# A change to a kernel

A Trainium2 kernel in Tile. Each change is traced through the code before it is run; then its result is given, and at the end why.

## The inputs

From the reference program:

~~~python
D_MODEL = 1024
BATCH = 1
SEQ = 512
DEPTH = 2
CHUNK = 64
SGU_GROUPS = 4
SGU_GROUP_DIM = 64
SGU_WIDTH = SGU_GROUPS * SGU_GROUP_DIM
SGU_BLOCK = 128
RET_HEADS = 4
RET_KDIM = 64
RET_VDIM = 64
POOL_WINDOWS = (2, 4, 8, 16)
POOL_GROUP_DIM = 64
POOL_WIDTH = 4 * POOL_GROUP_DIM
MLA_HEADS = 4
MLA_Q_RANK = 256
MLA_KV_RANK = 128
MLA_NOPE_DIM = 64
MLA_ROPE_DIM = 32
MLA_V_DIM = 64
Q_BLOCK = 128
ROPE_BASE = 10000.0
N_BRANCH = 4
BRANCH_WIDTH = 256
D_FF = 2816
PLE_DIM = 256
ALPHA = (2 * DEPTH) ** 0.25
BETA = (8 * DEPTH) ** -0.25
LN_EPS = 1e-5
RMS_EPS = 1e-6
GN_EPS = 1e-5
IN_SIZES = (SGU_WIDTH, SGU_WIDTH,
            RET_HEADS * RET_KDIM, RET_HEADS * RET_KDIM, RET_HEADS * RET_VDIM, RET_HEADS * RET_VDIM,
            POOL_WIDTH,
            MLA_Q_RANK, MLA_KV_RANK, MLA_ROPE_DIM,
            N_BRANCH * D_MODEL)
IN_COLS = sum(IN_SIZES)
kernel_name = 'hybrid_gated_streaming_block'
~~~

The reference program's inputs, by name, type and shape:

~~~text
x: float32 [1, 512, 1024]
p: float32 [2, 1, 512, 256]
positions: int32 [1, 512]
ffn1_up: float32 [2, 1024, 5632]
ffn1_down: float32 [2, 2816, 1024]
ln1_g: float32 [2, 1024]
ln1_b: float32 [2, 1024]
w_in: float32 [2, 1024, 6304]
sgu_ln_g: float32 [2, 256]
sgu_ln_b: float32 [2, 256]
sgu_w: float32 [2, 4, 128, 128]
sgu_b: float32 [2, 4, 128]
pool_w: float32 [2, 4, 64, 64]
pool_scale: float32 [2, 256]
mla_q_norm: float32 [2, 256]
mla_kv_norm: float32 [2, 128]
mla_w_uq: float32 [2, 256, 384]
mla_w_ukv: float32 [2, 128, 512]
w_branch: float32 [2, 4, 256, 1024]
w_out: float32 [2, 1024, 1024]
ln2_g: float32 [2, 1024]
ln2_b: float32 [2, 1024]
ffn2_up: float32 [2, 1024, 5632]
ffn2_down: float32 [2, 2816, 1024]
w_ple_gate: float32 [2, 1024, 1024]
w_ple: float32 [2, 256, 1024]
ln3_g: float32 [2, 1024]
ln3_b: float32 [2, 1024]
~~~

## The kernel

This version passes the check below. Parts that the changes do not touch are left out, as marked.

~~~python
import math
from contextlib import ExitStack
import numpy as np
import concourse.bass as bass
import concourse.tile as tile
from concourse import mybir
F32 = mybir.dt.float32
F32R = mybir.dt.float32r
I32 = mybir.dt.int32
AF = mybir.ActivationFunctionType
ALU = mybir.AluOpType
AX = mybir.AxisListType
PSUM = bass.MemoryType.PSUM
DRAM = bass.MemoryType.DRAM
P = 128
D = 1024
KD = D // P
SEQ = 512
NT = SEQ // P
# ... lines 20 to 26 stand in the diff
QSCALE = float(np.float32(96.0 ** -0.5))
class Chain:
    def __init__(self, gen):
        self.gen, self.ready, self.done = gen, 0.0, False
class Weave:
    def __init__(self):
        self.now, self.chains, self.depth = 0.0, [], 0
    def tick(self, us):
        self.now += us
        if self.depth == 0:
            for c in list(self.chains):
                if not c.done and c.ready <= self.now:
                    self.step(c)
    def step(self, c):
        self.depth += 1
        try:
            wait = next(c.gen)
            c.ready = self.now + wait
# ... lines 45 to 48 left out
    def spawn(self, gen):
        c = Chain(gen)
        self.chains.append(c)
        self.step(c)
        return c
    def need(self, *cs):
        for c in cs:
            while not c.done:
                self.now = max(self.now, c.ready)
                self.step(c)
class Trunk:
    def __init__(self, tc, ctx, t):
        self.tc, self.nc, self.t = tc, tc.nc, t
        pool = lambda *a, **k: ctx.enter_context(tc.tile_pool(*a, **k))
        self.const = pool(name="const", bufs=1)
        self.ring = pool(name="ring", bufs=1)
        self.small = pool(name="small", bufs=4)
        self.dram = pool(name="dram", bufs=1, space=DRAM)
        self.psum = pool(name="psum", bufs=8, space=PSUM)
        c = self.const
        self.xh = c.tile([P, KD, SEQ], F32R, tag="xh", name="xh")
        self.xl = c.tile([P, KD, SEQ], F32R, tag="xl", name="xl")
# ... lines 71 to 92 stand in the diff
        self.w.tick(max(ps.free_size() / 597.0, 0.212))
    def transpose(self, ps, src):
        self.nc.tensor.transpose(ps, src, self.ident)
        self.w.tick(0.107)
    def split(self, hi, lo, src):
        self.nc.scalar.copy(hi, src)
        self.nc.vector.tensor_tensor(lo, src, hi.bitcast(F32), op=ALU.subtract)
    def load(self, out, in_):
        self.nc.sync.dma_start(out=out, in_=in_)
    def rstd(self, var, eps, n, name):
        nc = self.nc
        r = self.small.tile([P, n], F32, tag="rs" + name, name="rs" + name)
        nc.vector.tensor_scalar(r, var, eps, None, op0=ALU.add)
# ... lines 106 to 123 stand in the diff
                self.nc.sync.dma_start(out=x[:, j, :], in_=self.t["xT"][:, 2 * kk + j, :])
                self.split(self.xh[:, 2 * kk + j, :], self.xl[:, 2 * kk + j, :], x[:, j, :])
            for q in range(1, 4):
                weight(q)
        for kk in range(KD // 2):
            for w, p in zip(ws, ps):
# ... lines 130 to 141 stand in the diff
        self.sin = c.tile([P, NT, NF], F32, tag="sin", name="sin")
        two_pi = 2.0 * math.pi
        def parts(v, n, bits):
            out = []
            for _ in range(n):
                m, e = math.frexp(v)
                q = math.trunc(m * 2 ** bits) / 2 ** bits * 2.0 ** e
                out.append(q)
                v -= q
            return out + [v]
        A, B, C = two_pi * 2048, two_pi, 65536.0
        a1, a2, a3 = parts(A, 2, 12)
        b1, b2, b3 = parts(B, 2, 12)
# ... lines 155 to 169 stand in the diff
                v.tensor_scalar(k, src, scale, magic, op0=ALU.mult, op1=ALU.add)
                v.tensor_scalar(k, k, -magic, None, op0=ALU.add)
            def add(x, k, c):
                v.scalar_tensor_tensor(x, k, c, x, op0=ALU.mult, op1=ALU.add)
            def turn(x):
                rnd(k, x, 1.0 / B)
                for c in (b1, b2, b3):
                    add(x, k, -c)
            rnd(m, r, 1.0 / C)
            add(r, m, -C)
            add(r, m, c1)
            rnd(k, r, 1.0 / A)
            add(r, k, -a1)
            add(r, k, -a2)
            v.tensor_scalar(e, k, a3, None, op0=ALU.mult)
# ... lines 185 to 194 left out
            v.tensor_tensor(r, r, s, op=ALU.add)
# ... lines 196 to 199 left out
            v.scalar_tensor_tensor(s, r, -1.0, r, op0=ALU.mult, op1=ALU.max)
            v.tensor_scalar(s, s, -1.0, 0.5 * math.pi, op0=ALU.mult, op1=ALU.add)
            nc.scalar.activation(self.cos, s, AF.Sin)
    def load_res(self, z, src):
        for i in range(NT):
            self.load(z[i], src[i])
    def load_gb(self, g, b, l, which):
        self.load(g, self.t[f"ln{which}_g"][l].partition_broadcast(P))
        self.load(b, self.t[f"ln{which}_b"][l].partition_broadcast(P))
    def stats(self, z, i, half):
# ... lines 210 to 216 stand in the diff
        r = self.rstd(mv[:, 1:2], 4e-5, 1, "ln")
        cols = [slice(j * 512, (j + 1) * 512) for j in range(2)]
        for c in cols:
            nc.vector.scalar_tensor_tensor(z[:, c], z[:, c], mv[:, 0:1], g[:, c], op0=ALU.subtract, op1=ALU.mult)
        for j, c in enumerate(cols):
            nc.vector.scalar_tensor_tensor(z[:, c], z[:, c], r[:, 0:1], b[:, c], op0=ALU.mult, op1=ALU.add)
            if last:
                nc.sync.dma_start(out=self.t["out"][i][:, c], in_=z[:, c])
        if last:
            return
        self.load(self.scratch[i], z)
        for j in range(2):
            yield 8.5 if j == 0 else 1.0
            ps = self.bank("lnT", [P, 4, P])
            for q in range(4):
                k = 4 * j + q
# ... lines 233 to 238 stand in the diff
    def up_mm(self, ps, w, c0, c1):
        for k in range(KD):
            s = slice(k * P, (k + 1) * P)
            self.mm3(ps[:, c0:c1], w[0][:, s], w[1][:, s], self.xh[:, k, c0:c1], self.xl[:, k, c0:c1],
# ... lines 243 to 337 stand in the diff
        pl = pp.tile([P, 2, SEQ], F32R, tag="pl", name="pl")
        self.load(ps_, self.t["pT"][l])
        self.split(ph, pl, ps_)
        return ph, pl
    def ple(self, l, z, pp, pt):
        nc, t = self.nc, self.t
        ph, pl = pt
        for half in range(2):
            wp = self.weights(t["wple"][l, half])
            pws = []
            for i in range(NT):
                s = slice(i * P, (i + 1) * P)
                pw = self.bank("pw")
                for k in range(2):
                    m = slice(k * 512, (k + 1) * 512)
                    self.mm3(pw, ph[:, k, s], pl[:, k, s], wp[0][:, m], wp[1][:, m], k == 0, k == 1)
                pws.append(pw)
            for i, pg in self.tok_proj("pg", t["wpg"][l, :, half], 512):
                tg = pp.tile([P, 512], F32, tag="tg", name="tg", bufs=2)
                nc.scalar.activation(tg, pg, AF.Tanh, scale=0.5)
                nc.vector.scalar_tensor_tensor(tg, tg, 1.0, pws[i], op0=ALU.add, op1=ALU.mult)
                zs = z[i][:, half * 512:(half + 1) * 512]
                nc.vector.scalar_tensor_tensor(zs, zs, ALPHA2, tg, op0=ALU.mult, op1=ALU.add)
    def tok_proj(self, name, src, n):
        ws = [self.weights(src[pr], 2 * n) for pr in range(4)]
# ... lines 363 to 371 left out
    def rope(self, o, x, i, half, col, pool, nh):
        c = self.cos[:, i, col:col + half].unsqueeze(1).to_broadcast([P, nh, half])
        s = self.sin[:, i, col:col + half].unsqueeze(1).to_broadcast([P, nh, half])
        tt = pool.tile([P, 2, nh, half], F32, tag="t2", name="rt", bufs=T2)
        t1, t2 = tt[:, 0], tt[:, 1]
        x1, x2, o1, o2 = x[:, :, :half], x[:, :, half:], o[:, :, :half], o[:, :, half:]
        v = self.nc.vector
        v.tensor_tensor(t1, x2, s, op=ALU.mult)
        v.tensor_tensor(t2, x1, s, op=ALU.mult)
        v.tensor_tensor(o1, x1, c, op=ALU.mult)
        v.tensor_tensor(o2, x2, c, op=ALU.mult)
        v.tensor_tensor(o1, o1, t1, op=ALU.subtract)
        v.tensor_tensor(o2, o2, t2, op=ALU.add)
    def to_feature(self, y, src, i):
        ps = self.bank("yT", [P, 2, P])
        for k in range(2):
            self.transpose(ps[:, k, :], src[:, k * P:(k + 1) * P])
        sl = (slice(None), slice(0, 2), slice(i * P, (i + 1) * P))
        self.split(y[0][sl], y[1][sl], ps)
# ... lines 391 to 397 stand in the diff
            def branch(b, y, final=None):
                for f in range(KD):
                    if f % 4 == 0:
                        wb = self.weights(t["wbr"][l, b, f // 4])
# ... lines 402 to 408 stand in the diff
                        m = slice((2 * (f % 4) + k) * P, (2 * (f % 4) + k + 1) * P)
                        self.mm3(ps, wb[0][:, m], wb[1][:, m], y[0][:, k, :], y[1][:, k, :], k == 0, k == 1)
                    if f not in accs:
# ... lines 412 to 418 stand in the diff
                        self.split(final[:, 0, f, :], final[:, 1, f, :], accs[f])
            with tc.tile_pool(name=f"chain{l}", bufs=1, reuse_waits="tile") as cp:
                y0, y2, y1 = pair(0), pair(2), pair(1)
                c0 = self.sgu(l, cp, y0)
                c2 = self.pooling(l, cp, y2)
                c1 = self.retention(l, cp, y1)
                need(*c2)
                branch(2, y2)
                need(c0)
                y3 = pair(3)
                c3 = self.mla(l, cp, y3)
                branch(0, y0)
                need(c1[0])
                need(*c1[1])
# ... lines 433 to 445 stand in the diff
                        for k in (2 * pr, 2 * pr + 1):
                            s, m = slice(i * P, (i + 1) * P), slice((k % 2) * 512, (k % 2 + 1) * 512)
                            self.mm3(ps[i], mg[:, 0, k, s], mg[:, 1, k, s], w[0][:, m], w[1][:, m],
                                     k == 0, k == KD - 1)
                    def add(i):
                        zs = z[i][:, half * 512:(half + 1) * 512]
                        nc.vector.scalar_tensor_tensor(zs, zs, ALPHA2, ps[i], op0=ALU.mult, op1=ALU.add)
                        self.stats(z[i], i, half)
                    late = range(4 - LATE, 4) if half else []
                    for pr in range(4 - len(late)):
                        w = self.weights(t["wo"][l, pr, half])
                        for i in range(NT):
                            mm(pr, w, i)
                    ws = {pr: self.weights(t["wo"][l, pr, half]) for pr in late}
                    if half:
                        self.ln = []
                    for i in range(NT):
                        for pr in late:
# ... lines 464 to 470 stand in the diff
        gn = cp.tile([P, 384], F32, tag="gn", name="gn")
        self.load(gn[:, :256], t["mla_q_norm"][l].partition_broadcast(P))
        self.load(gn[:, 256:], t["mla_kv_norm"][l].partition_broadcast(P))
        qT = cp.tile([P, 4, SEQ], F32, tag="big8", name="qT", bufs=3)
        kT = cp.tile([P, 4, SEQ], F32, tag="big8", name="kT", bufs=3)
        kpe = cp.tile([P, NT, 32], F32, tag="kpe", name="kpe")
        vs = cp.tile([P, NT, 4, 64], F32, tag="t4", name="vs", bufs=2)
        def heads(i, ps):
            s = slice(i * P, (i + 1) * P)
            ss = self.small.tile([P, 2], F32, tag="ss", name="ss")
            cn = cp.tile([P, 384], F32, tag="t2", name="cn", bufs=T2)
            nc.scalar.activation(cn[:, :256], ps[:, :256], AF.Square, accum_out=ss[:, 0:1])
            nc.scalar.activation(cn[:, 256:], ps[:, 256:384], AF.Square, accum_out=ss[:, 1:2])
            v.tensor_scalar(ss[:, 0:1], ss[:, 0:1], 1.0 / 256, None, op0=ALU.mult)
# ... lines 485 to 490 left out
            pt = self.bank("cT", [P, 3, P])
# ... lines 492 to 498 left out
            wq, wkv = up
# ... lines 500 to 516 left out
            for src, dst, sc in ((qs, qT, QSCALE), (ks, kT, 1.0)):
                pt = self.bank("qkT", [P, 4, P])
# ... lines 519 to 521 left out
        def finish(i, pv, sm):
            v.reciprocal(sm, sm)
            yt = cp.tile([P, 4, 64], F32, tag="t2", name="yt", bufs=T2)
            v.tensor_tensor(yt, pv, sm.unsqueeze(2).to_broadcast([P, 4, 64]), op=ALU.mult)
            yield 1.5
            self.to_feature(y, yt.rearrange("p h e -> p (h e)"), i)
        def attend(ready):
# ... lines 529 to 532 left out
            for step in range(len(items) + 2):
                if step < len(items):
# ... lines 535 to 545 left out
                    pr = cp.tile([P, SEQ], F32, tag="t2", name="pr", bufs=T2)
# ... lines 547 to 555 left out
                if step >= 1 and step <= len(items):
                    i, h, pr = a.pop(0)
                    n = (i + 1) * P
                    pt = self.bank("prT")
# ... lines 560 to 566 left out
        up = []
        ready = [self.w.spawn(heads(i, ps)) for i, ps in self.tok_proj("mlap", t["wm"][l], 416)]
        return self.w.spawn(attend(ready)), fin
    def retention(self, l, cp, y):
# ... lines 571 to 587 left out
        def heads(i, ps):
# ... lines 589 to 594 left out
            pt = self.bank("rT", [P, 4, P])
# ... lines 596 to 600 left out
        ready = [self.w.spawn(heads(i, ps)) for i, ps in self.tok_proj("rqk", t["wqk"][l], 512)]
        vg = cp.tile([P, NT, 512], F32, tag="big8", name="vg", bufs=3)
        for i, ps in self.tok_proj("rvg", t["wvg"][l], 512):
            nc.scalar.copy(vg[:, i, :256], ps[:, :256])
            nc.scalar.activation(vg[:, i, 256:], ps[:, 256:], AF.Silu)
        def finish(i, o, far):
            yt = cp.tile([P, 4, 64], F32, tag="t2", name="yt", bufs=T2)
            if far is not None:
                v.tensor_tensor(yt, far, per_head(1), op=ALU.mult)
                v.tensor_tensor(yt, yt, o, op=ALU.add)
                o = yt
            sb = self.small.tile([P, 4, 6], F32, tag="gst", name="gst")
            mv = self.small.tile([P, 4, 2], F32, tag="gmv", name="gmv")
            for h in range(4):
                v.bn_stats(sb[:, h, :], o[:, h, :])
                v.bn_aggr(mv[:, h, :], sb[:, h, :])
            r = self.rstd(mv[:, :, 1], 1e-5, 4, "gn")
            v.tensor_tensor(yt, o, mv[:, :, 0:1].to_broadcast([P, 4, 64]), op=ALU.subtract)
            v.tensor_tensor(yt, yt, r.unsqueeze(2).to_broadcast([P, 4, 64]), op=ALU.mult)
            v.tensor_tensor(yt, yt, vg[:, i, 256:].rearrange("p (h e) -> p h e", e=64), op=ALU.mult)
            yield 6.0
            self.to_feature(y, yt.rearrange("p h e -> p (h e)"), i)
# ... lines 623 to 658 left out
    def sgu(self, l, cp, y):
# ... lines 660 to 662 left out
        gb = cp.tile([P, 2, 256], F32, tag="sgb", name="sgb")
        bs = cp.tile([P, 4], F32, tag="sbs", name="sbs")
# ... lines 665 to 671 left out
        for i, ps in self.tok_proj("suv", t["wuv"][l], 512):
            xh = cp.tile([P, 512], F32, tag="t2", name="sxh", bufs=T2)
# ... lines 674 to 701 left out
    def pooling(self, l, cp, y):
# ... lines 703 to 713 left out
        def windows(m, ps):
            z = cp.tile([P, 16 + SEQ], F32, tag="t2", name="pz", bufs=T2)
            s1 = cp.tile([P, 16 + SEQ], F32, tag="t2", name="ps1", bufs=T2)
# ... lines 717 to 730 left out
            yield 13.0
            po = self.bank("ppo")
            self.mm(po, wp[:, m, :], pl, True, True)
            hi, lo = y[0][:, m, :], y[1][:, m, :]
            nc.scalar.activation(hi, po, AF.Copy, scale=psc[:, m:m + 1])
            v.scalar_tensor_tensor(lo, po, psc[:, m:m + 1], hi.bitcast(F32), op0=ALU.mult, op1=ALU.subtract)
        cs = []
        for m in range(2):
            w = self.weights(t["wp"][l, m])
            ps = self.bank("pp")
            self.ready(*range(NT))
            self.up_mm(ps, w, 0, SEQ)
            cs.append(self.w.spawn(windows(m, ps)))
        return cs
# ... lines 745 to 755 stand in the diff
def shape_constants():
    freq = np.concatenate([
        (10000.0 ** (-(np.arange(0, d, 2, dtype=np.float32) / np.float32(d)).astype(np.float64))).astype(np.float32)
        for d in (64, 32)])
    gamma = 1.0 - 2.0 ** (-5.0 - np.arange(4))
    j, i = np.arange(P)[:, None], np.arange(P)[None, :]
    allowed = (j // 64) <= (i // 64)
    decay = np.where(allowed[:, None, :], gamma[None, :, None] ** np.abs(i - j)[:, None, :] * 0.125, 0.0)
# ... lines 764 to 769 left out
        for half in range(2):
# ... lines 771 to 774 left out
def layout(a):
    a = {k: np.asarray(v) for k, v in a.items()}
    L = DEPTH
    o = {}
    x = a["x"].reshape(SEQ, D)
    o["x"] = x.reshape(NT, P, D)
    o["xT"] = x.reshape(SEQ, KD, P).transpose(2, 1, 0)
    o["pT"] = a["p"].reshape(L, SEQ, 2, P).transpose(0, 3, 2, 1)
    o["pos"] = a["positions"].reshape(NT, P).T
    def stat(w, nm):
        lead, nk = w.shape[:-2], w.shape[-2] // P
        n = len(lead)
        w = w.reshape(*lead, nk, P, nm, P)
        w = w.transpose(*range(n), n + 2, n + 1, n, n + 3)
        return w.reshape(*lead, nm, P, nk * P)
    def mov(w, n):
        k, m = w.shape[-2], w.shape[-1]
        w = w.reshape(L, k // (2 * P), 2, P, m // n, n)
# ... lines 793 to 800 stand in the diff
    o["wvg"] = mov(w[:, :, 1024:1536], 512)[:, :, 0]
    o["wp"] = stat(w[:, :, 1536:1792], 2)
    o["wm"] = mov(w[:, :, 1792:2208], 416)[:, :, 0]
    o["wg"] = stat(w[:, :, 2208:], 32).reshape(L, 4, KD, P, D).transpose(0, 2, 1, 3, 4)
    o["wbr"] = (stat(a["w_branch"], KD).reshape(L, 4, 2, 4, P, 256).transpose(0, 1, 2, 4, 3, 5)
                .reshape(L, 4, 2, P, D))
    o["wo"] = mov(a["w_out"], 512)
    o["wpg"] = mov(a["w_ple_gate"], 512)
    o["wple"] = mov(a["w_ple"], 512)[:, 0]
    o["w_uq"] = a["mla_w_uq"].reshape(L, 2, P, 384).transpose(0, 2, 1, 3).reshape(L, P, 768)
# ... lines 811 to 832 left out
~~~

## The check

Each version is built for the chip and then run in the instruction-level simulator with its race detector on. The run must end, and the outputs must be finite and agree with the reference within bounds. A version can fail by a data race, a semaphore race, a deadlock, NaN or inf, wrong values, a read of memory that it has not written, or a refusal by the build. The simulator fills memory that was never written with NaN and refuses most reads of bytes that still belong to an earlier tile. Tile gives a tile its slot at its first write; tiles of one tag take their slots in the order in which the code first writes them, while other ready work may be reordered; a deadlock over slots is found when the kernel is built.

## Change 1, to the kernel above

~~~diff
--- before.py
+++ after.py
@@ -20,7 +20,9 @@
 DEPTH = 2
 NFF = 22
 ALPHA2 = 2.0 * float(np.float32((2 * DEPTH) ** 0.25))
-CHUNKS = ((0, 10), (10, 22))
+CHUNKS = ((0, 6), (6, 12), (12, 18), (18, 22))
+HT = SEQ // 2
+HK = KD // 2
 T2 = 7
 LATE = 4
 GELU_C = math.sqrt(2.0 / math.pi)
@@ -71,22 +73,66 @@
         self.ident = c.tile([P, P], F32, tag="ident", name="ident")
         self.mhalf = c.tile([P, 8], F32, tag="mhalf", name="mhalf")
         self.st, self.ln = {}, []
+        self.tt = None
         self.scratch = [self.dram.tile([P, D], F32, tag=f"xs{i}", name=f"xs{i}") for i in range(NT)]
         self.w = Weave()
     def bank(self, name, shape=None):
         return self.psum.tile(shape or [P, 512], F32, tag="b", name=name)
+    def slot(self):
+        return [self.ring.tile([P, 1024], F32R, tag=q, name=q, bufs=6) for q in ("whi", "wlo")]
+    def stage(self):
+        return self.ring.tile([P, 1024], F32, tag="stage", name="stage", bufs=4)
+    def halves(self, src, n):
+        h, lo = self.slot()
+        self.split(h[:, :n], lo[:, :n], src[:, :n])
+        return h, lo
     def weights(self, src, n=1024):
-        s = self.ring.tile([P, 1024], F32, tag="stage", name="stage", bufs=3)
-        h = self.ring.tile([P, 1024], F32R, tag="whi", name="whi", bufs=6)
-        lo = self.ring.tile([P, 1024], F32R, tag="wlo", name="wlo", bufs=6)
+        s = self.stage()
         self.nc.sync.dma_start(out=s[:, :n], in_=src)
-        self.split(h[:, :n], lo[:, :n], s[:, :n])
-        return h, lo
-    def mm3(self, ps, lh, ll, rh, rl, start, stop):
+        return self.halves(s, n)
+    def up_blocks(self, src):
+        v = self.nc.vector
+        part = lambda w, j: tuple(q[:, 512 * j:512 * j + 512] for q in w)
+        r, q, e = self.stage(), self.stage(), self.stage()
+        two = lambda t: t.rearrange("p (b c) -> p b c", b=2)
+        self.load(two(r), src[:, 0:2, :])
+        self.load(two(q), src[:, 2:3, :].to_broadcast([P, 2, 512]))
+        self.load(e[:, :512], src[:, 3, :])
+        self.nc.gpsimd.dma_start(out=two(q), in_=src[:, 0::3, :], accum_op=ALU.add)
+        wr = self.halves(r, 1024)
+        wq = self.halves(q, 1024)
+        v.tensor_tensor(e[:, 512:], q[:, 512:], r[:, :512], op=ALU.add)
+        we = self.halves(e, 1024)
+        v.tensor_tensor(r[:, 512:], r[:, 512:], e[:, 512:], op=ALU.add)
+        wf = self.halves(r[:, 512:], 512)
+        return {"A11": part(wr, 0), "A12": part(wr, 1), "S3": part(wq, 0), "S1": part(wq, 1),
+                "A22": part(we, 0), "S2": part(we, 1), "S4": part(wf, 0)}
+    def dn_blocks(self, src):
+        nc, n = self.nc, 768
+        a11, s1 = self.stage(), self.stage()
+        self.load(a11[:, :n], src[:, 0, :])
+        self.load(s1[:, :n], src[:, 2, :])
+        nc.gpsimd.dma_start(out=s1[:, :n], in_=src[:, 3, :], accum_op=ALU.add)
+        yield self.halves(a11, n)
+        yield self.halves(s1, n)
+        nc.vector.tensor_tensor(s1[:, :n], s1[:, :n], a11[:, :n], op=ALU.add)
+        yield self.halves(s1, n)
+        a12, s3 = self.stage(), self.stage()
+        self.load(a12[:, :n], src[:, 1, :])
+        self.load(s3[:, :n], src[:, 2, :])
+        nc.gpsimd.dma_start(out=s3[:, :n], in_=src[:, 0, :], accum_op=ALU.add)
+        yield self.halves(a12, n)
+        yield self.halves(s3, n)
+        nc.vector.tensor_tensor(a12[:, :n], a12[:, :n], s1[:, :n], op=ALU.add)
+        yield self.halves(a12, n)
+        a22 = self.stage()
+        self.load(a22[:, :n], src[:, 3, :])
+        yield self.halves(a22, n)
+    def mm3(self, ps, lh, ll, rh, rl, start, stop, **more):
         mm = self.nc.tensor.matmul
-        mm(ps, lh, rl, start=start, stop=False)
-        mm(ps, ll, rh, start=False, stop=False)
-        mm(ps, lh, rh, start=False, stop=stop)
+        mm(ps, lh, rl, start=start, stop=False, **more)
+        mm(ps, ll, rh, start=False, stop=False, **more)
+        mm(ps, lh, rh, start=False, stop=stop, **more)
         self.w.tick(3 * max(ps.free_size() / 2370.0, 0.105))
     def mm(self, ps, l, r, start, stop):
         self.nc.tensor.matmul(ps, l, r, start=start, stop=stop)
@@ -106,18 +152,22 @@
         nc.gpsimd.tensor_tensor(r, r, self.mhalf[:, :n], op=ALU.pow)
         return r
     def begin(self, up, fp):
-        ws = [[self.ring.tile([P, 1024], F32R, tag=q, name=q, bufs=6) for q in ("whi", "wlo")] for _ in range(4)]
-        raw = [fp.tile([P, 1024], F32, tag="h", name=f"w0_{q}", bufs=12) for q in range(4)]
+        v = self.nc.vector
+        ws = [self.slot() for _ in range(4)]
+        raw = [self.stage() for q in range(4)]
         ps = [self.bank("up") for _ in range(4)]
-        warm = fp.tile([P, SEQ], F32R, tag="h", name="warm", bufs=12)
-        self.nc.vector.memset(warm.bitcast(F32), 0.0)
+        warm = self.temp("warm")
+        self.nc.vector.memset(warm.bitcast(F32)[:, :SEQ], 0.0)
+        warm = warm.bitcast(F32R)[:, :SEQ]
         for _ in range(12):
             self.nc.tensor.matmul(ps[3], warm[:, :P], warm, start=True, stop=True)
+        xs = [fp.tile([P, HK, SEQ], F32, tag="h", name=f"x0_{q}", bufs=3) for q in range(2)]
         for kk in range(KD // 2):
             c = slice(256 * kk, 256 * kk + 256)
-            x = fp.tile([P, 2, SEQ], F32, tag="h", name=f"x0_{kk}", bufs=12)
+            x = xs[kk // 2][:, 2 * (kk % 2):2 * (kk % 2) + 2, :]
             def weight(q):
-                self.nc.sync.dma_start(out=raw[q][:, c], in_=up[q // 2, q % 2][:, c])
+                self.nc.sync.dma_start(out=raw[q][:, c], in_=up[q // 2][:, 2 * (q % 2):2 * (q % 2) + 2, :]
+                                       .rearrange("p b c -> p (b c)")[:, c])
                 self.split(ws[q][0][:, c], ws[q][1][:, c], raw[q][:, c])
             weight(0)
             for j in range(2):
@@ -130,12 +180,63 @@
                 for k in (2 * kk, 2 * kk + 1):
                     c = slice(k * P, (k + 1) * P)
                     self.mm3(p, w[0][:, c], w[1][:, c], self.xh[:, k, :], self.xl[:, k, :], k == 0, k == KD - 1)
+        for j in range(0, HK, 2):
+            t = self.temp("xt").rearrange("p (c k n) -> p c k n", c=4, k=2)
+            b = [[xs[r][:, j:j + 2, c * HT:(c + 1) * HT] for c in range(2)] for r in range(2)]
+            v.tensor_tensor(t[:, 0], b[0][0], b[0][1], op=ALU.subtract)
+            self.combine(t, b[0][1], b[1][0], b[1][1])
+            self.split(self.th[:, :, j:j + 2, :], self.tl[:, :, j:j + 2, :], t)
         return ps
-    def constants(self):
+    def combine(self, t, b12, b21, b22):
+        v = self.nc.vector
+        v.tensor_tensor(t[:, 2], b22, b12, op=ALU.subtract)
+        v.scalar_tensor_tensor(t[:, 1], t[:, 0], -1.0, b22, op0=ALU.mult, op1=ALU.subtract)
+        v.scalar_tensor_tensor(t[:, 3], t[:, 1], -1.0, b21, op0=ALU.mult, op1=ALU.subtract)
+    def open_tt(self):
+        self.tt = ExitStack()
+        p = self.tt.enter_context(self.tc.tile_pool(name="tt", bufs=1, reuse_waits="tile"))
+        self.th, self.tl = [p.tile([P, 4, HK, HT], F32R, tag=q, name=q) for q in ("th", "tl")]
+        self.temp = lambda name: p.tile([P, 2048], F32, tag="hf", name=name)
+    def close_tt(self):
+        self.tt.close()
+        self.tt = None
+    def xop(self, c):
+        if c[0] == "T":
+            q = int(c[1]) - 1
+            return [(self.th[:, q, k, :], self.tl[:, q, k, :]) for k in range(HK)]
+        r, s = int(c[1]) - 1, int(c[2]) - 1
+        return [tuple(x[:, r * HK + k, s * HT:(s + 1) * HT] for x in (self.xh, self.xl)) for k in range(HK)]
+    def unit(self, w, tp):
+        nc = self.nc
+        X, Y, Z = [self.bank(q, [P, HT]) for q in ("sX", "sY", "sZ")]
+        sn = tp.tile([P, 3, HT], F32, tag="sn", name="sn", bufs=1)
+        cc = tp.tile([P, SEQ], F32, tag="cc", name="cc", bufs=2)
+        nb = tp.tile([P, HT], F32, tag="nb", name="nb", bufs=2)
+        tt = nc.vector.tensor_tensor
+        def product(ps, a, b, first):
+            for k, (rh, rl) in enumerate(self.xop(b)):
+                c = slice(k * P, (k + 1) * P)
+                self.mm3(ps, w[a][0][:, c], w[a][1][:, c], rh, rl, first and k == 0, k == HK - 1,
+                         skip_group_check=True)
+        product(X, "A11", "B11", True)
+        nc.scalar.copy(sn[:, 0], X)
+        product(Y, "S1", "T1", True)
+        nc.scalar.copy(sn[:, 2], Y)
+        product(X, "S2", "T2", False)
+        nc.scalar.copy(sn[:, 1], X)
+        product(Z, "A12", "B21", True)
+        tt(cc[:, :HT], Z, sn[:, 0], op=ALU.add)
+        product(X, "S3", "T3", False)
+        tt(nb, X, sn[:, 2], op=ALU.add)
+        product(Y, "S4", "B22", False)
+        tt(cc[:, HT:], Y, sn[:, 1], op=ALU.add)
+        product(X, "A22", "T4", False)
+        return cc, X, nb
+    def constants(self, scratch):
         self.load(self.ident, self.t["ident"])
         self.nc.gpsimd.memset(self.mhalf, -0.5)
-        self.trig()
-    def trig(self):
+        self.trig(scratch)
+    def trig(self, scratch):
         nc, t, c = self.nc, self.t, self.const
         NF = 48
         self.cos = c.tile([P, NT, NF], F32, tag="cos", name="cos")
@@ -155,15 +256,16 @@
         c1, c2, c3, c4 = parts(C - two_pi * round(C / two_pi), 3, 8)
         magic = 12582912.0
         v = nc.vector
-        with self.tc.tile_pool(name="trig", bufs=1) as tp:
-            pi = tp.tile([P, NT], I32, tag="pi", name="pi")
+        if scratch is not None:
+            pi = scratch[:, :NT].bitcast(I32)
             nc.sync.dma_start(out=pi, in_=t["pos"])
-            fr = tp.tile([P, NF], F32, tag="fr", name="fr")
+            fr = scratch[:, NT:NT + NF]
             nc.sync.dma_start(out=fr, in_=t["freq"].partition_broadcast(P))
-            pf = tp.tile([P, NT], F32, tag="pf", name="pf")
+            pf = scratch[:, NT + NF:2 * NT + NF]
             v.tensor_copy(pf, pi)
-            mk = lambda n: tp.tile([P, NT, NF], F32, tag=n, name=n)
-            r, k, s, e, m = mk("r"), mk("k"), mk("s"), mk("e"), mk("m")
+            o, n = 2 * NT + NF, NT * NF
+            r, k, s, e, m = [scratch[:, o + q * n:o + (q + 1) * n].rearrange("p (t f) -> p t f", t=NT)
+                             for q in range(5)]
             v.tensor_tensor(r, pf.unsqueeze(2).to_broadcast([P, NT, NF]),
                             fr.unsqueeze(1).to_broadcast([P, NT, NF]), op=ALU.mult)
             def rnd(k, src, scale):
@@ -210,7 +312,7 @@
         if half == 0:
             self.st[i] = self.small.tile([P, 2, 6], F32, tag="st", name="st", bufs=5)
         self.nc.vector.bn_stats(self.st[i][:, half, :], z[:, half * 512:(half + 1) * 512])
-    def norm(self, z, i, g, b, last):
+    def norm(self, z, i, g, b, last, blocks):
         nc = self.nc
         mv = self.small.tile([P, 2], F32, tag="mv", name="mv")
         nc.vector.bn_aggr(mv, self.st[i])
@@ -233,6 +335,21 @@
                 self.transpose(ps[:, q, :], z[:, k * P:(k + 1) * P])
             sl = (slice(None), slice(4 * j, 4 * j + 4), slice(i * P, (i + 1) * P))
             self.split(self.xh[sl], self.xl[sl], ps)
+            if not blocks or i < NT // 2:
+                continue
+            if j == 0:
+                self.w.need(self.ln[i - NT // 2])
+                t = self.temp("xt").rearrange("p (c k n) -> p c k n", c=4, k=HK)
+                sl = (slice(None), slice(0, HK), slice((i - 2) * P, (i - 1) * P))
+                nc.scalar.copy(t[:, 2], ps)
+                nc.vector.tensor_tensor(t[:, 0], self.xl[sl].bitcast(F32), ps, op=ALU.subtract)
+                nc.vector.tensor_tensor(t[:, 0], t[:, 0], self.xh[sl].bitcast(F32), op=ALU.add)
+            else:
+                sl = (slice(None), slice(HK, KD), slice((i - 2) * P, (i - 1) * P))
+                self.combine(t, t[:, 2], self.xh[sl].bitcast(F32), ps)
+                nc.vector.tensor_tensor(t[:, 3], t[:, 3], self.xl[sl].bitcast(F32), op=ALU.subtract)
+                sl = (slice(None), slice(None), slice(None), slice((i - 2) * P, (i - 1) * P))
+                self.split(self.th[sl], self.tl[sl], t)
     def ready(self, *toks):
         if self.ln:
             self.w.need(*(self.ln[i] for i in toks))
@@ -243,95 +360,134 @@
                      k == 0, k == KD - 1)
     def ffn(self, l, which, res, last):
         nc, t = self.nc, self.t
-        up, dn = t[f"up{which}"][l], t[f"dn{which}"][l]
-        with ExitStack() as ctx:
-            if which == 2:
-                pp = ctx.enter_context(self.tc.tile_pool(name=f"ple{l}", bufs=1, reuse_waits="tile"))
-                pt = self.load_p(l, pp)
-            fp = ctx.enter_context(self.tc.tile_pool(name=f"ffn{l}{which}", bufs=1, reuse_waits="tile"))
-            z = [fp.tile([P, D], F32, tag=f"z{i}", name=f"z{i}") for i in range(NT)]
-            g, b = [fp.tile([P, D], F32, tag=q, name=q) for q in ("lng", "lnb")]
+        v = nc.vector
+        up, dn, dnp = t[f"up{which}"][l], t[f"dn{which}"][l], t[f"dnp{which}"][l]
+        pool = lambda n: self.tc.tile_pool(name=f"{n}{l}{which}", bufs=1, reuse_waits="tile")
+        with pool("z") as zp:
+            first_use = l == 0 and which == 1
+            if first_use:
+                scratch = zp.tile([P, D], F32, tag="z3", name="trig")
+            z = []
             def load_rows():
+                z.extend(zp.tile([P, D], F32, tag=f"z{i}", name=f"z{i}") for i in range(NT))
                 self.load_res(z, res)
-                self.load_gb(g, b, l, 1 if which == 1 else 3)
-            if l or which == 2:
+            if not first_use:
                 load_rows()
             if which == 2:
-                self.ple(l, z, pp, pt)
-            lead = 2 if which == 1 else 0
-            alpha = ALPHA2 if which == 1 else None
-            h = {}
-            def finish(tt, pa, pb):
-                sa = fp.tile([P, SEQ], F32, tag="sa", name="sa", bufs=2)
-                hm = fp.tile([P, SEQ], F32, tag="hm", name="hm", bufs=2)
-                ht = fp.tile([P, 2, SEQ], F32R, tag="h", name="h", bufs=12)
-                nc.scalar.activation(sa, pa, AF.Silu)
-                nc.vector.tensor_tensor(hm, sa, pb, op=ALU.mult)
-                self.split(ht[:, 0, :], ht[:, 1, :], hm)
-                h[tt] = ht
-            def accumulate(i, half, ps):
-                zs = z[i][:, half * 512:(half + 1) * 512]
-                if alpha is not None and first:
-                    nc.vector.scalar_tensor_tensor(zs, zs, alpha, ps, op0=ALU.mult, op1=ALU.add)
+                with pool("ple") as pp:
+                    self.ple(l, z, pp, self.load_p(l, pp))
+            with pool("ffn") as fp:
+                self.ffn_body(l, which, last, fp, z, up, dn, dnp, load_rows, scratch if first_use else None)
+    def ffn_body(self, l, which, last, fp, z, up, dn, dnp, load_rows, scratch):
+        nc, t = self.nc, self.t
+        v = nc.vector
+        lead = 2 if which == 1 else 0
+        alpha = ALPHA2 if which == 1 else None
+        h, hf = {}, {}
+        def gated(tt, j, out, sa, b, sign):
+            if sign < 0:
+                v.scalar_tensor_tensor(out, b, -1.0, sa, op0=ALU.mult, op1=ALU.mult)
+            else:
+                v.tensor_tensor(out, sa, b, op=ALU.mult)
+        def finish(tt, cc, bs, sign, blocked):
+            pr, odd = divmod(tt, 2)
+            if not blocked:
+                if not odd:
+                    h[pr] = fp.tile([P, 2, 2, SEQ], F32R, tag="h", name="hp", bufs=3)
+                for j in range(2):
+                    c = slice(j * HT, (j + 1) * HT)
+                    gated(tt, j, cc[:, c], cc[:, c], bs[j], sign)
+                self.split(h[pr][:, odd, 0, :], h[pr][:, odd, 1, :], cc)
+                return
+            if not odd:
+                hf[pr] = self.temp("hf").rearrange("p (c n) -> p c n", c=8)
+            f = hf[pr]
+            for j in range(2):
+                gated(tt, j, f[:, (1, 0, 2, 3)[2 * odd + j], :], cc[:, j * HT:(j + 1) * HT], bs[j], sign)
+            if odd:
+                v.tensor_tensor(f[:, 4], f[:, 1], f[:, 0], op=ALU.subtract)
+                self.combine(f[:, 4:], f[:, 0], f[:, 2], f[:, 3])
+                h[pr] = fp.tile([P, 2, 7, HT], F32R, tag="h", name="hb", bufs=3)
+                self.split(h[pr][:, 0], h[pr][:, 1], f[:, 1:])
+        where = {"B11": 0, "B21": 1, "B22": 2, "T1": 3, "T2": 4, "T3": 5, "T4": 6}
+        def down(ci, k0, k1, first):
+            for g in range(2):
+                ws = self.dn_blocks(dn[ci, g])
+                acc = {(q, i): self.bank(f"d{q}", [P, HT]) for q in "XYZ" for i in range(2)}
+                steps = (("X", "B11", 1, 0, 1), ("Y", "T1", 1, 1, -1), ("X", "T2", 0, 1, 1), ("Z", "B21", 1, 0, 1),
+                         ("X", "T3", 0, 1, -1), ("Y", "B22", 0, 1, 1), ("X", "T4", 0, 0, -1))
+                seen = set()
+                for n, ((q, b, start, th, sign), w) in enumerate(zip(steps, ws)):
+                    for i in range(2):
+                        ps = acc[q, i]
+                        for j, pr in enumerate(range(k0 // 2, k1 // 2)):
+                            s, m = slice(i * P, (i + 1) * P), slice(j * HT, (j + 1) * HT)
+                            hh = h[pr][:, :, where[b], s]
+                            self.mm3(ps, hh[:, 0], hh[:, 1], w[0][:, m], w[1][:, m], bool(start) and j == 0,
+                                     pr == k1 // 2 - 1, skip_group_check=True)
+                        dh = 1 if n in (1, 4, 6) else 0
+                        c = slice(dh * 512 + g * HT, dh * 512 + (g + 1) * HT)
+                        zs = z[2 * th + i][:, c]
+                        op = ALU.add if sign > 0 else ALU.subtract
+                        if first and alpha is not None and (th, dh, i) not in seen:
+                            v.scalar_tensor_tensor(zs, zs, alpha, ps, op0=ALU.mult, op1=op)
+                        else:
+                            v.tensor_tensor(zs, zs, ps, op=op)
+                        seen.add((th, dh, i))
+        def down_last(k0, k1, g, b):
+            prs = range(k0 // 2, k1 // 2)
+            ws = {(pr, half): self.weights(dnp[pr - k0 // 2, half]) for half in range(2) for pr in prs}
+            self.ln = []
+            for i in range(NT):
+                for half in range(2):
+                    ps = self.bank(f"dn{i}")
+                    for pr in prs:
+                        w = ws[pr, half]
+                        for j in range(2):
+                            s, m = slice(i * P, (i + 1) * P), slice(j * 512, (j + 1) * 512)
+                            self.mm3(ps, h[pr][:, j, 0, s], h[pr][:, j, 1, s], w[0][:, m], w[1][:, m],
+                                     2 * pr + j == k0, 2 * pr + j == k1 - 1)
+                    zs = z[i][:, half * 512:(half + 1) * 512]
+                    v.tensor_tensor(zs, zs, ps, op=ALU.add)
+                    self.stats(z[i], i, half)
+                self.ln.append(self.w.spawn(self.norm(z[i], i, g, b, last, which == 2)))
+        for ci, (k0, k1) in enumerate(CHUNKS):
+            first, tail = ci == 0, ci == len(CHUNKS) - 1
+            tt = k0
+            if first and lead:
+                if l == 0:
+                    ps = self.begin(up, fp)
                 else:
-                    nc.vector.tensor_tensor(zs, zs, ps, op=ALU.add)
-                if tail:
-                    self.stats(z[i], i, half)
-            for ci, (k0, k1) in enumerate(CHUNKS):
-                first, tail = ci == 0, ci == len(CHUNKS) - 1
-                tt = k0
-                if first and lead:
-                    if l == 0:
-                        ps = self.begin(up, fp)
-                    else:
-                        ws = [self.weights(up[q // 2, q % 2]) for q in range(4)]
-                        ps = [self.bank("up") for _ in range(4)]
-                        for c0 in (0, 256):
-                            self.ready(c0 // P, c0 // P + 1)
-                            for w, p in zip(ws, ps):
-                                self.up_mm(p, w, c0, c0 + 256)
-                    for q in range(lead):
-                        finish(q, ps[2 * q], ps[2 * q + 1])
-                    tt = lead
-                while tt < k1:
-                    if l == 0 and which == 1 and tt == lead + 2:
-                        self.constants()
-                        load_rows()
-                    ps = []
-                    for ab in range(2):
-                        w = self.weights(up[tt, ab])
-                        p = self.bank("up")
-                        self.up_mm(p, w, 0, SEQ)
-                        ps.append(p)
-                    finish(tt, *ps)
-                    tt += 1
-                for half in range(2):
-                    ps = [self.bank(f"dn{i}") for i in range(NT)]
-                    pairs = list(range(k0 // 2, k1 // 2))
-                    late = pairs[-LATE:] if tail and half else []
-                    def mm(pr, w, i):
-                        for j in range(2):
-                            k = 2 * pr + j
-                            s, m = slice(i * P, (i + 1) * P), slice(j * 512, (j + 1) * 512)
-                            self.mm3(ps[i], h[k][:, 0, s], h[k][:, 1, s], w[0][:, m], w[1][:, m],
-                                     k == k0, k == k1 - 1)
-                    for pr in pairs:
-                        if pr in late:
-                            continue
-                        w = self.weights(dn[pr, half])
-                        for i in range(NT):
-                            mm(pr, w, i)
-                    if late:
-                        ws = [self.weights(dn[pr, half]) for pr in late]
-                        self.ln = []
-                        for i in range(NT):
-                            for pr, w in zip(late, ws):
-                                mm(pr, w, i)
-                            accumulate(i, half, ps[i])
-                            self.ln.append(self.w.spawn(self.norm(z[i], i, g, b, last)))
-                    else:
-                        for i in range(NT):
-                            accumulate(i, half, ps[i])
+                    ws = [self.weights(up[q // 2][:, 2 * (q % 2):2 * (q % 2) + 2, :].rearrange("p b c -> p (b c)"))
+                          for q in range(4)]
+                    ps = [self.bank("up") for _ in range(4)]
+                    for c0 in (0, 256):
+                        self.ready(c0 // P, c0 // P + 1)
+                        for w, p in zip(ws, ps):
+                            self.up_mm(p, w, c0, c0 + 256)
+                for q in range(lead):
+                    cc = fp.tile([P, SEQ], F32, tag="cc", name="cc", bufs=2)
+                    nc.scalar.activation(cc, ps[2 * q], AF.Silu)
+                    finish(q, cc, [ps[2 * q + 1][:, j * HT:(j + 1) * HT] for j in range(2)], 1, True)
+                tt = lead
+            if tail:
+                gb = fp.tile([P, 2, D], F32, tag="h", name="gb", bufs=3)
+                g, b = gb[:, 0, :], gb[:, 1, :]
+                self.load_gb(g, b, l, 1 if which == 1 else 3)
+            while tt < k1:
+                if scratch is not None and tt == lead + 2:
+                    self.constants(scratch)
+                    load_rows()
+                w = self.up_blocks(up[tt])
+                self.ready(*range(NT))
+                cc, X, nb = self.unit(w, fp)
+                nc.scalar.activation(cc, cc, AF.Silu)
+                finish(tt, cc, (X, nb), -1, not tail)
+                tt += 1
+            if tail:
+                down_last(k0, k1, g, b)
+            else:
+                down(ci, k0, k1, first)
     def load_p(self, l, pp):
         ps_ = pp.tile([P, 2, SEQ], F32, tag="ps", name="ps_")
         ph = pp.tile([P, 2, SEQ], F32R, tag="ph", name="ph")
@@ -391,7 +547,9 @@
     def mix(self, l, res):
         nc, t, tc = self.nc, self.t, self.tc
         spawn, need = self.w.spawn, self.w.need
-        with tc.tile_pool(name=f"mixo{l}", bufs=1, reuse_waits="tile") as op:
+        with ExitStack() as outer:
+            op_ = outer.enter_context(ExitStack())
+            op = op_.enter_context(tc.tile_pool(name=f"mixo{l}", bufs=1, reuse_waits="tile"))
             def pair(b):
                 return [op.tile([P, 2, SEQ], F32R, tag=f"y{j}", name=f"y{b}{j}", bufs=3) for j in range(2)]
             accs = {}
@@ -402,7 +560,7 @@
                     w = self.weights(t["wg"][l, f, b])
                     ps = self.bank("gate")
                     self.up_mm(ps, w, 0, SEQ)
-                    tg = op.tile([P, SEQ], F32, tag="gate", name="gate", bufs=3)
+                    tg = op.tile([P, SEQ], F32, tag="gate", name="gate", bufs=2)
                     nc.scalar.activation(tg, ps, AF.Tanh, scale=0.5)
                     ps = self.bank("br")
                     for k in range(2):
@@ -412,7 +570,7 @@
                         accs[f] = op.tile([P, SEQ], F32, tag=f"acc{f}", name=f"acc{f}")
                         nc.vector.scalar_tensor_tensor(accs[f], tg, 1.0, ps, op0=ALU.add, op1=ALU.mult)
                         continue
-                    pr = op.tile([P, SEQ], F32, tag="pr", name="pr", bufs=2)
+                    pr = op.tile([P, SEQ], F32, tag="pr", name="pr", bufs=1)
                     nc.vector.scalar_tensor_tensor(pr, tg, 1.0, ps, op0=ALU.add, op1=ALU.mult)
                     nc.vector.tensor_tensor(accs[f], accs[f], pr, op=ALU.add)
                     if final is not None:
@@ -433,13 +591,16 @@
                 branch(1, y1)
                 need(c3[0])
                 need(*c3[1])
-            with tc.tile_pool(name=f"tail{l}", bufs=1, reuse_waits="tile") as mp:
+            with tc.tile_pool(name=f"tailz{l}", bufs=1, side="right", reuse_waits="tile") as zp, \
+                    tc.tile_pool(name=f"tail{l}", bufs=1, side="right", reuse_waits="tile") as mp:
                 mg = mp.tile([P, 2, KD, SEQ], F32R, tag="mg", name="mg")
-                z = [mp.tile([P, D], F32, tag=f"z{i}", name=f"z{i}") for i in range(NT)]
-                g, b_ = [mp.tile([P, D], F32, tag=q, name=q) for q in ("lng", "lnb")]
+                z = [zp.tile([P, D], F32, tag=f"z{i}", name=f"z{i}") for i in range(NT)]
+                g, b_ = [zp.tile([P, D], F32, tag=q, name=q) for q in ("lng", "lnb")]
                 self.load_res(z, res)
                 self.load_gb(g, b_, l, 2)
                 branch(3, y3, mg)
+                op_.close()
+                self.open_tt()
                 for half in range(2):
                     ps = [self.bank(f"wo{i}") for i in range(NT)]
                     def mm(pr, w, i):
@@ -464,7 +625,7 @@
                             mm(pr, ws[pr], i)
                         add(i)
                         if half:
-                            self.ln.append(spawn(self.norm(z[i], i, g, b_, False)))
+                            self.ln.append(spawn(self.norm(z[i], i, g, b_, False, True)))
     def mla(self, l, cp, y):
         nc, t = self.nc, self.t
         v = nc.vector
@@ -745,11 +906,14 @@
     def run(self):
         res = [self.t["x"][i] for i in range(NT)]
         with self.tc.manual_schedule(engines={mybir.EngineType.PE}):
+            self.open_tt()
             for l in range(DEPTH):
                 self.ffn(l, 1, res, False)
+                self.close_tt()
                 res = self.scratch
                 self.mix(l, res)
                 self.ffn(l, 2, res, l == DEPTH - 1)
+            self.close_tt()
 def trunk(tc, t):
     with ExitStack() as ctx:
         Trunk(tc, ctx, t).run()
@@ -793,8 +957,11 @@
         return w.transpose(0, 1, 4, 3, 2, 5).reshape(L, k // (2 * P), m // n, P, 2 * n)
     for q in (1, 2):
         w = stat(a[f"ffn{q}_up"], 44)
-        o[f"up{q}"] = w.reshape(L, 2, NFF, P, D).transpose(0, 2, 1, 3, 4)
-        o[f"dn{q}"] = mov(a[f"ffn{q}_down"], 512)
+        o[f"up{q}"] = w.reshape(L, 2, NFF, P, D).transpose(0, 2, 3, 1, 4).reshape(L, NFF, P, 4, 512)
+        w = a[f"ffn{q}_down"]
+        o[f"dnp{q}"] = mov(w[:, 18 * P:], 512)
+        w = w[:, :18 * P].reshape(L, 3, 3, 2, P, 2, 2, 256)
+        o[f"dn{q}"] = w.transpose(0, 1, 6, 4, 5, 3, 2, 7).reshape(L, 3, 2, P, 4, 768)
     w = a["w_in"]
     o["wuv"] = mov(w[:, :, 0:512], 512)[:, :, 0]
     o["wqk"] = mov(w[:, :, 512:1024], 512)[:, :, 0]
~~~

### Trace

1. Hunks in order.
   - Constants: CHUNKS becomes four ranges; HT=256, HK=4.
   - Ring and helpers: `stage` goes from 3 to 4 buffers. New: `slot`, `halves`, `up_blocks`, `dn_blocks` (accumulating gpsimd DMAs). `mm3` takes extra keywords.
   - `begin`: raw uses `stage`, x moves to two 8 KiB `h` tiles, T blocks are built.
   - New: `combine`, `open_tt`, `xop`, `unit` (banks X, Y, Z).
   - `trig`: temporaries move into a z3 tile.
   - `norm`: builds th/tl for tokens 256 and up.
   - `ffn`: split in two; new `finish`, `down`, `down_last`.
   - `mix`: gate 2 buffers, pr 1, tail pools on the right, `open_tt` midway.
   - `run`: opens and closes tt.
   - `layout`: up and dn reordered, dnp added.

2. Up layout. `reshape(L, 2, NFF, P, D).transpose(0, 2, 3, 1, 4)` gives [P, ab, 1024], viewed as [P,4,512]: 0=A11, 1=A12 (k 4 to 7), 2=A21, 3=A22. In `up_blocks`, r=[A11,A12]. q starts as [A21,A21], and `src[:, 0::3, :]` adds [A11,A22], so S3=A21+A11 and S1=A21+A22. Then e[512:]=S1+A11=S2 and r[512:]=A12+S2=S4. The dictionary names match these halves.

3. Are the products right, given that signs differ from the usual form? T blocks: t0=B11-B12, t2=B22-B12, t1=-t0-B22, t3=-t1-B21=B11-B12+B22-B21.
   - X=A11·B11, Z=A12·B21, so cc[:HT]=C11.
   - X+S2·t1 is the second partial. S2=A21+A22+A11 and t1=B12-B11-B22. Y=S1·t0+S4·B22.
   - The sum for C12: A11B11+S2(B12-B11-B22)+S1(B11-B12)+(A12+S2)B22. The S2 terms leave S2(B12-B11); with S2=S1+A11 this cancels S1 and gives A11B12+A12B22. Correct.
   - X+S3·t2+A22·t3: A11B11+(S1+A11)(B12-B11-B22)+(A21+A11)(B22-B12)+A22(B11-B12+B22-B21). A11 cancels. A21 leaves -B11, A22 leaves -B21. So X=-C21. Adding S1·t0 before the last product gives -C22.
   - `finish(tt, cc, (X, nb), -1, ...)` multiplies by -1. The signs close.

4. Down. The transpose puts index 4 as dh*2+odd and the 768 columns as j*256+n. `dn_blocks` yields A11, S1, S2, A12, S3, S4, A22, the order of `steps`. Destinations: step 0 and 3 go to C11; 1 (minus) and 4 (minus) to C22; 2 and 5 to C12; 6 (minus) to C21. `dh = 1 if n in (1, 4, 6)` and the `th` column agree. `seen` scales by alpha once per (th, dh, i) and is fresh per g, whose columns differ. In `finish`, f[1]=B11, f[0]=B12, f[2]=B21, f[3]=B22, f[4..7]=T. The split of f[:,1:] matches `where`. For chunk 18 to 22, dnp starts at row 18*P and is indexed pr-9: 0 and 1.

5. PSUM groups. X gets start only in A11's k=0, and is read by ScalarE between products, then continued with start=False. Does the read or a later group clear the bits? By the Trainium skill's PSUM page, in this kernel, whose transposes are all fp32, only a first_mm matmul or transpose clears them, over its own bank; the page also allows a synchronised read mid-group. X, Y, Z are separate bank-padded tiles, so no other start touches X. The six accumulators of `down` fit in 8 banks. Vector operands: `tt(cc, Z, sn)`, `tt(nb, X, sn)` and gated(X, cc) each have one PSUM input.

6. Accumulating DMA. q is loaded on sync, then added to from gpsimd. The DMA page warns that nothing holds the bytes in an accumulate and that two DMAs need a semaphore wait. Both write tile q through its own access pattern, so Tile orders the write after the write. Accumulate is legal from GpSimd. The later in-place r[512:] and s1 updates follow the earlier splits of the same tile, an ordered write after read.

7. `begin` and `norm` T blocks. xs[kk//2] holds k 0 to 3 and 4 to 7, so b[r][c] is right. In `norm` with i=2: j=0 stores B12 in t[2], t0=xl-ps+xh of token block 0, guarded by `need(self.ln[i - NT // 2])`. j=1 has ps=B22, B21 from xh with xl subtracted afterwards from t3. Shapes: 2048/(4*4)=128. Correct. Is t (one buffer) a trap if norm 3 reaches j=0 before norm 2's j=1? Norm 3's transposes need only z and a bank, so PE proceeds to norm 2's j=1 and frees t. No cycle.

8. `h` slots, three. Chunk 0: xs take two, freed after the xt work; pairs 0,1,2 follow. The middle chunks wait for the previous `down`. The tail: gb, then pairs 9 and 10. `hf` is released by the odd split before the next pair. `stage` 4: begin needs exactly 4, a unit 3, and `dn_blocks`' fifth tile takes a11's slot, last read at S2. whi/wlo: 4 per unit, 7 rotating per g in use order. No held slot waits on a later one.

9. Trig scratch: 4+48+4+5*192=1016 of 1024 columns. The real z3 is written by `load_rows` after `constants`, under the same tag, so it waits for the release. z is loaded at tt=4, before `down` at tt=6.

10. Space, in bytes. const 34848; ring 65536; tt 40960; z 16384; ffn: h 3*14336=43008, sn 3072, cc 4096, nb 2048, together 52224. Sum 209952; limit about 212,800, leaving about 2,850. The printed `small` tags, at 32-byte rounding, take about 1344, so near 1.5 KB remains for unprinted small tags of tens of bytes. In `mix`, ring grows 4096 and op shrinks 4096 (gate 2048, pr 2048), a net of zero. Right-side tail 57344 plus op 47104 also fits.

11. Pool order: op closes on the left while the right pools stand, then tt opens left. ffn2 stacks above it and all close in reverse. Pending norms use z after its pool closes; z now lies at 40 to 56 KiB, under the end of op and the start of chain. Could PE order a chain matmul, fed by a tile at z3's place, before z3's transposes? Those come about 8.5 and 9.5 us after the norm starts; the first token's projection takes about 5.2 us, and sgu's own delay stands in left-out lines. Nothing printed puts it earlier. For tt, norms with blocks run only while it is open.

12. Weighing. No printed line yields a fault. The riskiest new access is the accumulate onto q, closed by the tile dependency on q; the remaining doubts are the thin space margin and the changed z overlap. The forecast is a pass.

Verdict before the run: it passes the check (chance of passing: 72 in 100).

### Result

The version passed the check. It also gave the right result on a Trainium2 chip.

## Why change 1 passed

A near version deadlocked:

~~~text
DeadlockException: Deadlock detected!
Tile whi_5667 (needed by I-5669, InstTensorCopy from kernel.py::144) is waiting for a slot of tag 'whi' (without tag= or offset=, a tile's tag is its name) of pool 'ring' (bufs=5); all of that tag's slots are held by whi_5533, whi_5539, whi_5545, whi_5551, whi_5661.
Tile stage_6065 (needed by I-6066, InstDMACopy from kernel.py::91) is waiting for a slot of tag 'stage' (without tag= or offset=, a tile's tag is its name) of pool 'ring' (bufs=4); all of that tag's slots are held by stage_5665, stage_5823, stage_5829, stage_5984.
If the tiles on a line above must be live at the same time, raise bufs= for their tag or give some of them another tag.
[cut]
~~~

From that version to this one (the hunks that bear on the fault; 9 others are left out):

~~~diff
--- before.py
+++ after.py
@@ -80,5 +80,5 @@
         return self.psum.tile(shape or [P, 512], F32, tag="b", name=name)
     def slot(self):
-        return [self.ring.tile([P, 1024], F32R, tag=q, name=q, bufs=5) for q in ("whi", "wlo")]
+        return [self.ring.tile([P, 1024], F32R, tag=q, name=q, bufs=6) for q in ("whi", "wlo")]
     def stage(self):
         return self.ring.tile([P, 1024], F32, tag="stage", name="stage", bufs=4)
~~~

One place where this change can break is the weight ring. The change moves its tiles into `slot()` but keeps `bufs=6` for `whi` and `wlo`, as in the earlier passing `weights`.

The near version wrote `bufs=5` there. Its message says `whi_5667` waits while five tiles hold every slot: four spaced by 6 (`whi_5533`, `whi_5539`, `whi_5545`, `whi_5551`) and `whi_5661`, which is again 6 before `whi_5667`. A spacing of 6 fits one `weights` call: three tiles, a DMA and the two instructions of `split`. So four weights are held, a fifth is taken, and a sixth is wanted at the same time.

The message names only lines in `split` and `weights`, not their caller. A likely match is `mla`: `tok_proj` builds four weights at once, and the `heads` chains spawned inside its loop use two more, `wq, wkv = up`. PE follows written order, so the first four can still have matmuls to come after those of the pair. The lines that load `up` are left out.

The rule comes from the message: tiles live together need as many slots of their tag. Six live tiles fit six slots. Strassen-like units take four slots each, so they add no larger need. The waiting `stage` tile looks like a follow-on: `stage_5665`, just before `whi_5667`, is still held.

The trace in hindsight. Step 8 came nearest to deciding it: it counted the ring, "4 per unit, 7 rotating per g in use order". It looked only at the new users, and passed over `tok_proj` with `wq, wkv = up`, where the near version's five slots likely ran out. The byte sum 209952 and the 1344 for `small` recount correctly.

Step 10's small remainder and step 11's timing of `sgu` against the pending norms rested on left-out lines or estimates. The passing build settles the space and slot doubts for this version, and step 11's too. The chip run gave the right result, including the accumulating DMA of step 6.

To carry over. When a change rewrites a shared weight ring, count the tiles of one tag that are live together in every user, the untouched ones included: a four-weight set plus chains spawned inside its loop that need further weights.
